# A change to a kernel

A Trainium2 kernel in raw Bass. Each change is traced through the code before it is run; then its result is given, and at the end why.

## The inputs

From the reference program:

~~~python
D_MODEL = 2048
BATCH = 1
SEQ = 256
DEPTH = 2
N_META = 16
N_A = DEPTH // 2
N_B = DEPTH - N_A
HG_KDIM = 128
HG_HEADS = D_MODEL // HG_KDIM
HG_FDIM = HG_HEADS * HG_KDIM
HG_VDIM = D_MODEL // HG_HEADS
CHUNK = 64
FOX_HEADS = 16
FOX_HDIM = D_MODEL // FOX_HEADS
Q_BLOCK = 128
EPS = 1e-6
MASK_VALUE = -1e30
DEPTH_2 = 1
D_MIX = D_MODEL
CONV_CH = D_MIX // 2
HEAD_DIM = 64
N_Q_HEADS = (D_MIX - CONV_CH) // HEAD_DIM
N_KV_HEADS = 2
GQA_GROUP = N_Q_HEADS // N_KV_HEADS
ATTN_CH = N_Q_HEADS * HEAD_DIM
KV_CH = N_KV_HEADS * HEAD_DIM
IN_COLS = 2 * CONV_CH + ATTN_CH + 2 * KV_CH
CONV_K = 31
WINDOW = 128
BLOCK = 128
ROT_DIM = HEAD_DIM // 4
ROPE_THETA = 500000.0
N_KEYS = 128
N_EXPERTS = N_KEYS * N_KEYS
PEER_HEADS = 8
PEER_KEY_DIM = 256
PEER_HALF = PEER_KEY_DIM // 2
PEER_TOPK = 16
PEER_CHUNK = 128
_drawn_inputs = setup_inputs
def setup_inputs(seed=0):
    out = dict(first_inputs(seed))
    for name, value in second_inputs(seed + 1).items():
        if name != "x":
            out[name + "_2"] = value
    return out
def setup_inputs(seed=0):
    import zlib
    import numpy as np
    out = dict(_drawn_inputs(seed))
    spreads = {}
    factors = {'gamma_lb': 3.989,
     'a_out_norm': 2.921,
     'kv_norm': 5.494,
     'fox_b_f': 3.08,
     'fox_k_norm': 7.097,
     'b_norm': 5.394,
     'b_q_norm': 7.122,
     'norm1_g_2': 9.299,
     'conv_ln_g_2': 28.96,
     'conv_ln_b_2': 30.04,
     'q_norm_g_2': 31.841,
     'k_norm_g_2': 32.836,
     'attn_sinks_2': 57.656,
     'norm2_g_2': 21.488,
     'b_in_2': 8.0,
     'conv_dw_b_2': 8.0}
    for name, (base, spread) in spreads.items():
        noise = np.random.default_rng([zlib.crc32(name.encode()), seed]).standard_normal(out[name].shape)
        drawn = base * np.exp(spread * noise) if base else spread * noise
        out[name] = __import__('jax').numpy.asarray(drawn.astype(out[name].dtype))
    for name, factor in factors.items():
        out[name] = (out[name] * factor).astype(out[name].dtype)
    return out
~~~

## The kernel

This version passes the check below. Parts that the changes do not touch are left out, as marked.

~~~python
from contextlib import ExitStack
import numpy as np
import concourse.bass as bass
from concourse import mybir
ALU = mybir.AluOpType
ACT = mybir.ActivationFunctionType
F32 = mybir.dt.float32
F32R = mybir.dt.float32r
BF16 = mybir.dt.bfloat16
U32 = mybir.dt.uint32
I32 = mybir.dt.int32
AX_X = mybir.AxisListType.X
P = 128
D = 2048
KT = D // P
META = 16
SEQ = 256
L = META + SEQ
# ... lines 19 to 28 left out
TOPK = 16
# ... lines 30 to 43 left out
TILES = T_PEERQ + 2 * PEER_HEADS
SUBKEYS = 128
SEGS = 2
SEG = SUBKEYS // SEGS
T_U = [TILES + 2 * SEG * n for n in range(SEGS)]
T_V = [t + SEG for t in T_U]
TILES_ALL = TILES + 2 * SUBKEYS
STEP = 8
PARAMS = {}
# ... lines 53 to 60 left out
CONSTS = {}
# ... lines 62 to 72 left out
def constants():
    c = np.zeros((P, N_CONSTS), np.float32)
    def put(name, a):
        at, n = CONSTS[name]
# ... lines 77 to 83 left out
    for base in (0, HD):
# ... lines 85 to 117 left out
def static(v):
    return isinstance(v, int)
def need(eng, sem, value):
    if not static(value) or value > 0:
        eng.wait_ge(sem, value)
def within(i, n):
    return not static(i) or 0 <= i < n
class Chain:
    def __init__(self, eng, sem):
        self.eng, self.sem, self.base, self.n = eng, sem, 0, 0
    def link(self, ins):
        ins.then_inc(self.sem, 1)
        self.n += 1
        self.eng.wait_ge(self.sem, self.base + self.n)
    def run(self, body, full, count, tail):
        for i in range(full + 1):
            before = self.n
            body(i)
        per = self.n - before
        total = self.base + self.n
        with self.eng.Fori(full + 1, count) as i:
            self.base, self.n = total + (i - (full + 1)) * per, 0
            body(i)
            assert self.n == per
        self.base, self.n = total + (count - full - 1) * per, 0
        for i in range(count, count + tail):
            body(i)
class Named:
    pass
class Tile:
    def __init__(self, base, i, s):
        self.q = (base + s) % 4
        self.m = i + (base + s) // 4
        self.n = 4 * self.m + self.q
    def next(self):
        t = Tile.__new__(Tile)
        t.q = (self.q + 1) % 4
        t.m = self.m + (self.q == 3)
        t.n = self.n + 1
        return t
def build(nc, hT_in, params_in, consts_in, masks_in, pos_in, keys_in, w_in, u_in, v_in, out):
    with ExitStack() as ctx:
        def sem(name):
            return ctx.enter_context(nc.semaphore(name))
        def tensor(stack, name, shape, dt=F32, **kw):
            return stack.enter_context(nc.sbuf_tensor(name, shape, dt, **kw))
        params = tensor(ctx, "params", [P, N_PARAMS])
        consts = tensor(ctx, "consts", [P, N_CONSTS])
        rinv = tensor(ctx, "rinv", [P, L])
# ... lines 167 to 171 left out
        whi = tensor(ctx, "whi", [P, 4, D // 2], F32R)
        wlo = tensor(ctx, "wlo", [P, 4, D // 2], F32R)
        hT = tensor(ctx, "hT", [P, KT, L])
        xb = (tensor(ctx, "xb_hi", [P, KT, L], F32R), tensor(ctx, "xb_lo", [P, KT, L], F32R))
        innermost = ExitStack()
        xa = (tensor(innermost, "xa_hi", [P, KT, L], F32R), tensor(innermost, "xa_lo", [P, KT, L], F32R))
        bank = [ctx.enter_context(nc.psum_tensor(f"bank{i}", [P, 512], F32)) for i in range(8)]
# ... lines 179 to 182 left out
                tensor(st, "g_" + name, [P, L]) for name in ("qr", "fr", "vr", "zr", "qs", "fg", "kk", "zs", "sq_q",
                                                             "sq_f", "sq_z", "logf", "cum", "dmid", "dlast", "e_mid",
                                                             "e_nmid", "e_cum", "e_last", "qi", "ki", "qe", "ks",
                                                             "osq", "lnv", "rn", "on", "mm"))
# ... lines 187 to 219 left out
        with ExitStack() as st:
# ... lines 221 to 231 left out
            with ExitStack() as s2:
                c.side = tensor(s2, "c_side", [P, 8, SEQ])
# ... lines 234 to 241 left out
            c.stat = tensor(st, "c_stat", [P, 2, 16])
            c.posi = tensor(st, "c_posi", [P, SEQ], I32)
        innermost.close()
        e = Named()
# ... lines 246 to 268 stand in the diff
            r.keys = tensor(st, "r_keys", [P, 2 * PEER_HEADS, P])
            r.qT = tensor(st, "r_qT", [P, SEQ])
            r.work = tensor(st, "r_work", [P, GROUPS, SEQ])
            r.top = tensor(st, "r_top", [P, GROUPS, 2, TOPK])
# ... lines 273 to 283 left out
        def par(name, j=0, n=1, rows=P):
            at = PARAMS[name][0]
            return params[0:rows, bass.ds(at + j, n)]
        def con(name, rows=P):
            at, n = CONSTS[name]
            return consts[0:rows, at:at + n]
        token_at = {nc.scalar: 0, nc.vector: 0, nc.gpsimd: 0}
        def lone(eng):
            token_at[eng] = (token_at[eng] + 1) % 8
            k = 8 * list(token_at).index(eng) + token_at[eng]
            if eng is nc.scalar:
                eng.activation(token[:, k:k + 1], con("one"), ACT.Copy)
            elif eng is nc.vector:
                eng.memset(token[:, k:k + 1], 0.0)
            else:
                eng.tensor_tensor(token[:, k:k + 1], con("one"), con("one"), ALU.add)
        def at3(t, j, cols=slice(None)):
            return t[:, bass.ds(j, 1), cols]
        def one3(ap):
            return ap.rearrange("p (a n) -> p a n", a=1)
# ... lines 304 to 306 left out
        w_lo_done = [sem("w_lo_done0"), sem("w_lo_done1")]
        halves_done = sem("halves_done")
        evacuated = sem("evacuated")
# ... lines 310 to 323 left out
        def split_hi(act, t):
            act.wait_ge(w_loaded[t.q], 16 * t.m + 16)
            for half in range(2):
                need(act, halves_done, 2 * t.n + half - 3)
                act.activation(whi[:, (2 * t.q + half) % 4, :], raw[:, t.q, half * 1024:(half + 1) * 1024],
                               ACT.Copy).then_inc(w_hi_done, 1)
        def split_lo(eng, t, half):
            eng.wait_ge(w_hi_done, 2 * t.n + half + 1)
            slot = (2 * t.q + half) % 4
            eng.tensor_tensor(wlo[:, slot, :], raw[:, t.q, half * 1024:(half + 1) * 1024],
                              whi[:, slot, :].bitcast(F32), ALU.subtract).then_inc(w_lo_done[half], 1)
        def project(te, t, x, cols, skipped=0):
            n = cols.stop - cols.start
            need(te, evacuated, t.n - 1 - skipped)
            ps = bank[t.q % 2][:, 0:n]
            for half in range(2):
                te.wait_ge(w_lo_done[half], t.n + 1)
                if static(t.n) and t.n in FIRST:
                    te.wait_ge(x_split, SPLITS[t.n] - (8 if half == 0 else 0))
                slot = (2 * t.q + half) % 4
                for k in range(8):
                    kk = half * 8 + k
                    hi, lo = whi[:, slot, k * P:(k + 1) * P], wlo[:, slot, k * P:(k + 1) * P]
# ... lines 347 to 349 left out
                last.then_inc(halves_done, 1)
        def landed(eng, t):
            eng.wait_ge(halves_done, 2 * t.n + 2)
# ... lines 353 to 363 left out
        def out_tensor(te, ch, spec):
            base, x, cols, _, _, _ = spec
            n = cols.stop - cols.start
            if base not in FIRST:
                te.wait_ge(x_split, SPLITS[base])
            def body(i):
                for s in range(4):
                    project(te, Tile(base, i, s), x, slice(0, n))
            ch.run(body, 0, KT // 4, 0)
            te.wait_ge(sq_added, ADDED_BEFORE[base] + KT)
            te.wait_ge(root_done, {T_AOUT: 1, T_BOUT: 2, T_WOUT: 3}[base])
            te.matmul(SUM[:, 0:n], con("ones"), root[:, 0:n], start=True, stop=True).then_inc(sum_done, 1)
        def out_scalar(act, ch, spec):
            base, _, cols, gain, y, _ = spec
            n = cols.stop - cols.start
            def body(i):
                for s in range(4):
# ... lines 381 to 383 left out
                    if within(j - 1, KT):
                        act.wait_ge(evacuated, t.n)
# ... lines 386 to 395 left out
            act.wait_ge(sum_done, SUM_BEFORE[base] + 1)
# ... lines 397 to 400 left out
        def out_vector(ve, ch, spec, halves):
            base, _, cols, gain, y, nroot = spec
            n = cols.stop - cols.start
            def body(i):
                for s in range(4):
                    j, t = out_steps(base, i, s)
                    if within(j - 1, KT):
                        ve.wait_ge(halves_done, 2 * t.n)
                        ve.tensor_tensor(at3(hT, j - 1, cols), one3(bank[(t.q + 3) % 4 % 2][:, 0:n]),
                                         at3(hT, j - 1, cols), ALU.add).then_inc(evacuated, 1)
# ... lines 411 to 413 left out
                    if within(j - 1, KT):
                        ve.wait_ge(x_hi_done, SPLITS[base] + j)
                        ve.scalar_tensor_tensor(at3(y[1], j - 1, slice(0, n)), at3(hT, j - 1, cols),
                                                par(gain, j - 1), at3(y[0], j - 1, slice(0, n)).bitcast(F32),
                                                ALU.mult, ALU.subtract).then_inc(x_split, 1)
                        ve.wait_ge(sq_done, SQ_BEFORE[base] + j)
                        if static(j) and j == 1:
                            ins = ve.tensor_copy(root[:, 0:n], sq2[:, 0, 0:n])
                        else:
                            ve.wait_ge(sq_added, ADDED_BEFORE[base] + j - 1)
# ... lines 424 to 427 left out
            ve.wait_ge(w_lo_done[0], base + 1)
            ch.run(body, 1, 4, 1)
            ve.wait_ge(root_done, ROOT_AFTER[base])
            ve.reciprocal(rinv[:, 0:n], root[:, 0:n]).then_inc(rinv_done, 1)
        ROOT_AFTER = {T_AOUT: 2, T_BOUT: 3, T_WOUT: 4}
        def out_pool(po, ch, spec, halves):
            base = spec[0]
            def body(i):
                for s in range(4):
                    for half in halves:
                        split_lo(po, Tile(base, i, s).next(), half)
# ... lines 439 to 462 left out
        B_VT, B_KT, B_AT, B_DS, B_O = bank[3], bank[4], bank[5], bank[6], bank[7]
# ... lines 464 to 471 left out
        def hgrn_tensor(te, ch):
# ... lines 473 to 480 left out
            def body(h):
# ... lines 482 to 485 left out
                if within(h - 2, HEADS):
                    te.wait_ge(osq_done, h - 1)
                    te.matmul(SUM[:, 0:L], con("ones"), g.osq[:], start=True, stop=True).then_inc(osum_done, 1)
                if within(p, HEADS):
                    te.wait_ge(evacuated, 4 * p + 3)
# ... lines 491 to 493 left out
                    te.transpose(B_VT[0:META, 2 * P:3 * P], g.vr[:, 0:META], con("ident")).then_inc(vT_done, 1)
# ... lines 495 to 509 left out
                if within(p, HEADS):
# ... lines 511 to 516 left out
                    for chs in ((0, 1, 3), (2, 4)):
                        for c_ in chs:
                            cs, rows, n = span(c_)
                            if c_ < NCH:
                                ds = te.matmul(B_DS[:, c_ * P:(c_ + 1) * P], g.kst[rows, n, :], g.v[rows, n, :],
# ... lines 522 to 693 left out
            def body(h):
                for s in range(4):
                    split_lo(po, Tile(T_HGRN, h, s).next(), 1)
# ... lines 697 to 704 left out
            def body(i):
                for u in range(2):
                    h = 2 * i + u
                    if within(h, HEADS):
                        project(te, Tile(T_KV, i, 2 * u), xa, cols_all)
                        project(te, Tile(T_KV, i, 2 * u + 1), xa, cols_all)
                        te.wait_ge(ksq_done, h + 1)
                        need(te, krn_done, h)
                        if static(h) and h == 0:
                            te.wait_ge(root_done, 2)
                        te.matmul(SUM[:, 0:L], con("ones"), f.ksq[:], start=True, stop=True).then_inc(ksum_done, 1)
# ... lines 716 to 791 left out
            def body(i):
                for s in range(4):
                    split_lo(po, Tile(T_KV, i, s).next(), 1)
# ... lines 795 to 943 left out
            def body(i):
                for u in range(2):
                    h = 2 * i + u
                    if within(h, HEADS):
                        split_lo(po, Tile(T_QZ, i, 2 * u).next(), 1)
                    if within(h - 1, HEADS):
                        need(po, scores_done, h - 1)
                        po.tensor_tensor(f.LA[:], f.LF[:], con_onehot(h - 1).broadcast_to([P, SEQ]), ALU.mult).then_inc(aug_done, 1)
                        need(po, pt_done, h - 1)
                        po.tensor_copy(one3(f.vs[:]), at3(f.vT, h - 1)).then_inc(vs_done, 1)
                    if within(h, HEADS):
                        split_lo(po, Tile(T_QZ, i, 2 * u + 1).next(), 1)
                    if static(h) and h == HEADS:
                        break
# ... lines 958 to 970 left out
            def body(i):
                for s in range(4):
                    project(te, Tile(T_CONV, i, s), xb, slice(0, SEQ))
            ch.run(body, 0, CONV_T // 2, 0)
        def conv_scalar(act, ch):
            def body(i):
                for u in range(2):
                    j = 2 * i + u
                    if within(j, CONV_T):
                        split_hi(act, Tile(T_CONV, i, 2 * u).next())
                    if within(j - 1, CONV_T):
                        act.wait_ge(evacuated, Tile(T_CONV, i, 2 * u).n)
                        need(act, hconv_done, j - 1)
                        act.activation(c.sg[:], c.gr[:], ACT.Sigmoid, bias=par("b_in", CONV_T + j - 1))\
                            .then_inc(csig_done, 1)
                    if within(j, CONV_T):
                        split_hi(act, Tile(T_CONV, i, 2 * u + 1).next())
                    if within(j - 1, CONV_T):
                        side_products(act, j)
# ... lines 990 to 1058 left out
            def body(i):
                for s in range(4):
                    for half in range(2):
                        split_lo(po, Tile(T_CONV, i, s).next(), half)
                    if s % 2 and within(2 * i + s // 2 - 1, CONV_T):
                        side_sum(po, 2 * i + s // 2)
# ... lines 1065 to 1067 left out
        S = Named()
# ... lines 1069 to 1148 left out
        def swa_scalar(act, ch):
            for s in range(NSLOT + 6):
# ... lines 1151 to 1171 left out
                if s == 3:
                    act.wait_ge(S.mean, 1)
                    act.activation(c.mu[:], B_TB[:, 0:SEQ], ACT.Copy, scale=1.0 / (CONV_T * P)).then_inc(S.mu, 1)
# ... lines 1175 to 1187 left out
                if s - 2 in CONV_SLOTS:
                    k = CONV_SLOTS.index(s - 2)
                    act.wait_ge(S.cm, k + 1)
                    act.activation(xa[0][:, k, 0:SEQ], c.cm[:], ACT.Copy).then_inc(x_hi_done, 1)
# ... lines 1192 to 1205 left out
                if 0 <= j < NQ:
                    act.wait_ge(evacuated, T_SWQ + j + 1)
# ... lines 1208 to 1223 left out
                if s in CONV_SLOTS:
# ... lines 1225 to 1227 left out
                    act.activation(c.ar[:], c.kr[:], ACT.Ln, bias=con("one")).then_inc(S.cy, 1)
                j = s - 8
                if 0 <= j < NQ:
                    act.wait_ge(S.m, j + 1)
                    act.activation(xa[0][:, CONV_T + j, 0:SEQ], c.mm[:], ACT.Copy).then_inc(x_hi_done, 1)
        CONV_SLOTS = [6 + k for k in range(CONV_T)]
        def swa_vector(ve, ch):
            xcount = [0]
            def lo_part(tile_k, src):
                xcount[0] += 1
                ve.wait_ge(x_hi_done, SPLITS[T_CONV] + xcount[0])
                ve.tensor_tensor(xa[1][:, tile_k, 0:SEQ], src, xa[0][:, tile_k, 0:SEQ].bitcast(F32),
                                 ALU.subtract).then_inc(x_split, 1)
            for s in range(NSLOT + 6):
                t = Tile(T_SWK, 0, s)
                if s == 0:
# ... lines 1244 to 1246 left out
                    ve.tensor_tensor(c.gr[:], proj_ps(tp, SEQ), rinv[:, 0:SEQ], ALU.mult).then_inc(evacuated, 1)
# ... lines 1248 to 1260 left out
                if s == 1:
                    landed(ve, Tile(T_SWK, 0, 0))
                    ve.tensor_tensor(c.kr[:], proj_ps(Tile(T_SWK, 0, 0), SEQ), rinv[:, 0:SEQ], ALU.mult)\
                        .then_inc(evacuated, 1)
# ... lines 1265 to 1268 left out
                if s == 2:
                    landed(ve, Tile(T_SWV, 0, 0))
                    ve.tensor_tensor(c.vr[:], proj_ps(Tile(T_SWV, 0, 0), SEQ), rinv[:, 0:SEQ], ALU.mult)\
                        .then_inc(evacuated, 1)
# ... lines 1273 to 1277 left out
                if 0 <= j < NQ:
# ... lines 1279 to 1281 left out
                    ve.tensor_tensor(c.qr[:], proj_ps(tq, SEQ), rinv[:, 0:SEQ], ALU.mult).then_inc(evacuated, 1)
# ... lines 1283 to 1307 left out
                if s == 3:
# ... lines 1309 to 1311 left out
                    ve.tensor_tensor(c.cv[:], c.cv[:], one3(c.mu[:]).broadcast_to([P, CONV_T, SEQ]),
                                     ALU.subtract).then_inc(S.cen, 1)
# ... lines 1314 to 1355 left out
        def rotary(ve, ch, src, dst, done):
            ve.tensor_tensor(dst[:], src[:], c.cos[:], ALU.mult)
            ch.link(ve.tensor_tensor(c.t1[:], B_RO[:, 0:SEQ], c.sin[:], ALU.mult))
            ve.tensor_tensor(dst[:], dst[:], c.t1[:], ALU.add).then_inc(done, 1)
        S.q_f_k = sem("s_k_f")
        c.csqs = [c.csq[:], c.acc[:]]
        c.cys = [c.cy[:], c.sg[:]]
        S.soft, S.csig = sem("s_soft"), sem("s_csig")
# ... lines 1364 to 1373 left out
        def route_tensor(te, ch):
            te.wait_ge(rinv_done, 3)
            def body(i):
                for s in range(4):
                    j, t = 4 * i + s, Tile(T_PEERQ, i, s)
                    if within(j, 16):
                        project(te, t, xb, slice(0, SEQ))
                    if within(j - 1, 16):
                        te.wait_ge(evacuated, t.n)
                        need(te, R.top, j - 2)
                        for n in range(2):
                            last = te.matmul(one3(B_SUB[(s - 1) % 2][:, n * P:(n + 1) * P]),
                                             r.qT[:, n * P:(n + 1) * P], at3(r.keys, j - 1), start=True, stop=True)
                        last.then_inc(R.sub, 1)
                    if static(j) and j == 16:
                        break
            ch.run(body, 1, 4, 1)
        def route_scalar(act, ch):
            def body(i):
# ... lines 1393 to 1398 stand in the diff
            def head(h):
                for n in range(GROUPS):
                    cand3 = r.cand[:, n, :].rearrange("p (a b) -> p a b", a=TOPK)
                    last = ve.tensor_tensor(
                        cand3, r.top[:, n, 0, :].rearrange("p (a b) -> p a b", b=1).broadcast_to([P, TOPK, TOPK]),
                        r.top[:, n, 1, :].rearrange("p (a b) -> p a b", a=1).broadcast_to([P, TOPK, TOPK]), ALU.add)
# ... lines 1405 to 1410 left out
                iota = con("iota")[:, 0:TOPK].rearrange("p (a b) -> p a b", a=1).broadcast_to([P, TOPK, TOPK])
                for w in range(2):
                    for n in range(GROUPS):
                        last = ve.tensor_tensor(
                            r.oh[:, n, :, :],
                            r.cf[:, w, n, :].rearrange("p (a b) -> p a b", b=1).broadcast_to([P, TOPK, TOPK]),
# ... lines 1417 to 1428 left out
            def body(i):
                for s in range(4):
                    j, t = 4 * i + s, Tile(T_PEERQ, i, s)
                    if within(j, 16):
                        landed(ve, t)
                        need(ve, R.sub, j)
                        ve.tensor_tensor(r.qT[:], proj_ps(t, SEQ), rinv[:, 0:SEQ], ALU.mult).then_inc(evacuated, 1)
# ... lines 1436 to 1453 left out
            ve.tensor_tensor(g4, g4, rs.broadcast_to([P, GROUPS * PEER_HEADS, TOPK]), ALU.mult).then_inc(R.soft, 1)
            ve.wait_ge(R.soft, 3)
        def top16(ve, ch, src, val, idx, tile=None):
# ... lines 1457 to 1467 left out
            if tile is None:
# ... lines 1469 to 1474 left out
        def route_pool(po, ch):
            po.wait_ge(w_lo_done[0], T_PEERQ + 1)
            def body(i):
                for s in range(4):
                    for half in range(2):
                        split_lo(po, Tile(T_PEERQ, i, s).next(), half)
# ... lines 1481 to 1487 stand in the diff
        STEPS = SEQ // STEP
        def slots_tensor(te, ch):
            te.wait_ge(R.soft, 3)
            te.wait_ge(R.top, 16)
            for w, src in enumerate((e.e1, e.e2, e.gate)):
                for n in range(GROUPS):
                    last = te.transpose(bank[3 + w // 2][:, (w % 2 * GROUPS + n) * P:(w % 2 * GROUPS + n + 1) * P],
                                        src[:, n, :], con("ident"))
            last.then_inc(slots_tr, 1)
        def slots_scalar(act, ch):
# ... lines 1498 to 1618 stand in the diff
            te.wait_ge(evacuated, T_V[g_] - g_ * SEG)
            for b in range(8):
                te.matmul(bank[b][:].rearrange("p (a b) -> p a b", a=2), zeros_l, xb[0][:, 0:2, 0:SEQ], start=True,
                          stop=False)
            def body(i):
                for s in range(4):
                    j, t = 4 * i + s, Tile(T_V[g_], i, s)
                    te.wait_ge(coef_split, j + 1 + g_ * SEG)
                    final = static(j) and j == SEG - 1
                    for half in range(2):
                        te.wait_ge(w_lo_done[half], t.n + 1)
                        slot = (2 * t.q + half) % 4
                        for k in range(8):
                            kk = half * 8 + k
                            ps = bank[kk // 2][:, kk % 2 * SEQ:(kk % 2 + 1) * SEQ]
                            hi, lo = whi[:, slot, k * P:(k + 1) * P], wlo[:, slot, k * P:(k + 1) * P]
                            te.matmul(ps, hi, e.coef_hi[:, s % 2, :], start=False, stop=False)
# ... lines 1636 to 1638 left out
                        last.then_inc(halves_done, 1)
            ch.run(body, 0, SEG // 4 - 1, 1)
        def down_scalar(act, ch, g_):
            def coef_hi(j, b):
                act.activation(one3(e.coef_hi[:, b, :]), at3(e.coef, j), ACT.Copy).then_inc(coef_hi_done, 1)
            act.wait_ge(coef_done, SEG * (g_ + 1))
            coef_hi(0, 0)
            def body(i):
                for s in range(4):
                    j, t = 4 * i + s, Tile(T_V[g_], i, s)
                    if within_all(t.next(), i):
                        split_hi(act, t.next())
                    if within(j + 1, SEG):
                        act.wait_ge(halves_done, 2 * t.n)
                        lone(act)
                        coef_hi(j + 1, (s + 1) % 2)
            ch.run(body, 0, SEG // 4 - 1, 1)
        def down_vector(ve, ch, g_):
            def coef_lo(j, b):
                ve.wait_ge(coef_hi_done, j + 1 + g_ * SEG)
                ve.tensor_tensor(one3(e.coef_lo[:, b, :]), at3(e.coef, j), one3(e.coef_hi[:, b, :].bitcast(F32)),
                                 ALU.subtract).then_inc(coef_split, 1)
            coef_lo(0, 0)
            def body(i):
# ... lines 1663 to 1676 stand in the diff
        def _(sp):
            sp.dma_start(params[:], params_in).then_inc(inputs_in, 16)
            sp.dma_start(consts[:], consts_in).then_inc(inputs_in, 16)
            for k in range(4):
                sp.dma_start(hT[:, 4 * k:4 * k + 4, :], hT_in[:, 4 * k:4 * k + 4, :]).then_inc(inputs_in, 16)
                if k == 0:
                    sp.dma_start(raw[:, 0, :], w_in[0]).then_inc(w_loaded[0], 16)
            sp.dma_start(g.mask[:], masks_in[:, 0:TAB_H]).then_inc(inputs_in, 16)
            for q in range(1, 4):
                sp.dma_start(raw[:, q, :], w_in[q]).then_inc(w_loaded[q], 16)
            def weights(n0, n1, source):
                def load(q, m):
                    n = 4 * m + q
                    for half in range(2):
                        sp.wait_ge(w_lo_done[half], n - 3)
                    sp.dma_start(raw[:, q, :].rearrange("p (a b) -> p a b", a=1),
# ... lines 1693 to 1696 left out
                if n1 // 4 > n0 // 4:
                    with sp.Fori(n0 // 4, n1 // 4) as m:
                        for q in range(4):
                            load(q, m)
                for n in range(n1 // 4 * 4, n1):
                    load(n % 4, n // 4)
            weights(4, TILES, lambda n: w_in[bass.ds(n, 1)].rearrange("a p c -> p a c"))
            for g_ in range(SEGS):
                weights(T_U[g_], T_V[g_],
                        lambda n: u_in[bass.ds(n - T_U[g_] + g_ * SEG, 1)].rearrange("a p c -> p a c"))
                weights(T_V[g_], T_V[g_] + SEG, lambda n: v_in[:, bass.ds(n - T_V[g_] + g_ * SEG, 1), :])
            for b in range(8):
                sp.wait_ge(flushed, 8 * (SEGS - 1) + b + 1)
                sp.dma_start(out[:, 2 * b:2 * b + 2, :], hT[:, 2 * b:2 * b + 2, cols_q]).then_inc(stored, 16)
            sp.wait_ge(stored, 16 * 8)
        @block.tensor
        def _(te):
            ch = Chain(te, pool_chain)
            te.wait_ge(preset, 1)
            hgrn_tensor(te, ch)
            out_tensor(te, ch, OUT[0])
            kv_tensor(te, ch)
            qz_tensor(te, ch)
            out_tensor(te, ch, OUT[1])
            conv_tensor(te, ch)
            swa_tensor(te, ch)
# ... lines 1723 to 1731 stand in the diff
        def _(act):
            ch = Chain(act, act_chain)
            hgrn_scalar(act, ch)
            out_scalar(act, ch, OUT[0])
# ... lines 1736 to 1740 left out
            act.dma_start(c.mask[:], masks_in[:, TAB_H + MASK_F:]).then_inc(masks_c, 16)
            act.dma_start(c.posi[:], pos_in.partition_broadcast(P)).then_inc(masks_c, 16)
            conv_scalar(act, ch)
            swa_scalar(act, ch)
# ... lines 1745 to 1753 stand in the diff
        def _(ve):
            ch = Chain(ve, dve_chain)
            hgrn_vector(ve, ch)
# ... lines 1757 to 1762 left out
            conv_vector(ve, ch)
            ve.wait_ge(masks_c, 32)
            swa_vector(ve, ch)
# ... lines 1766 to 1774 stand in the diff
            hgrn_pool(po, ch)
            out_pool(po, ch, OUT[0], (1,))
            kv_pool(po, ch)
            qz_pool(po, ch)
            out_pool(po, ch, OUT[1], (1,))
            conv_pool(po, ch)
# ... lines 1781 to 1790 stand in the diff
    a = {k: np.asarray(v) for k, v in inputs.items()}
    def cols(v):
        return v.reshape(-1, P).T
    def tiles(w):
        n = w.shape[1] // P
        return w.reshape(KT, P, n, P).transpose(2, 1, 0, 3).reshape(n, P, D)
# ... lines 1797 to 1815 left out
    def put(name, v):
        at, n = PARAMS[name]
# ... lines 1818 to 1853 left out
~~~

## The check

Each version is built for the chip and then run in the instruction-level simulator with its race detector on. The run must end, and the outputs must be finite and agree with the reference within bounds. A version can fail by a data race, a semaphore race, a deadlock, NaN or inf, wrong values, a read of memory that it has not written, or a refusal by the build. The simulator fills memory that was never written with NaN and refuses most reads of bytes that still belong to an earlier tile.

## Change 1, to the kernel above

~~~diff
--- before.py
+++ after.py
@@ -246,23 +246,26 @@
         e.slots = tensor(ctx, "e_slots", [P, 2, SEQ], BF16)
         e.slot_gate = root[:, 0:SEQ]
         e.gates = tensor(ctx, "e_gates", [P, 3, SEQ], BF16)
-        e.iota = tensor(ctx, "e_iota", [P, SUBKEYS], BF16)
+        SPREAD_BYTES = STEP * (SUBKEYS + SUBKEYS // 2 + 4 * SEG)
         with ExitStack() as st:
-            e.row = tensor(st, "e_row", [P, 2, STEP, SUBKEYS], BF16)
-            e.one = tensor(st, "e_one", [P, 2, STEP, SEG], BF16)
-            e.col = tensor(st, "e_col", [P, 2, 3, STEP, SEG], BF16)
-            e.rest = tensor(st, "e_rest", [P, 2, SEQ])
+            e.iota_rep = tensor(st, "e_iota_rep", [P, SUBKEYS, STEP], BF16)
+            e.row = tensor(st, "e_row", [P, 2, SUBKEYS, STEP], BF16)
+            e.one = tensor(st, "e_one", [P, 2, SEG, STEP], BF16)
+            e.col = tensor(st, "e_col", [P, 2, 3, SEG, STEP], BF16)
+            with ExitStack() as s2:
+                e.hid = tensor(s2, "e_hid", [P, 2, SEQ])
+                e.act = tensor(s2, "e_act", [P, 2, SEQ])
+            with ExitStack() as s2:
+                e.coef_hi = tensor(s2, "e_coef_hi", [P, 2, SEQ], F32R)
+                e.coef_lo = tensor(s2, "e_coef_lo", [P, 2, SEQ], F32R)
+            with ExitStack() as s2:
+                e.rest = tensor(s2, "e_rest", [P, 2, SEQ])
         with ExitStack() as st:
-            e.hid = tensor(st, "e_hid", [P, 2, SEQ])
-            e.act = tensor(st, "e_act", [P, 2, SEQ])
-            e.coef_hi = tensor(st, "e_coef_hi", [P, 2, SEQ], F32R)
-            e.coef_lo = tensor(st, "e_coef_lo", [P, 2, SEQ], F32R)
-        with ExitStack() as st:
-            st.enter_context(nc.sbuf_tensor("e_skip", [P, STEP * (SUBKEYS + 4 * SEG) + 2 * SEQ], F32))
+            st.enter_context(nc.sbuf_tensor("e_skip", [P, SPREAD_BYTES + 4 * SEQ], F32))
             e.coef = tensor(st, "e_coef", [P, SEG, SEQ])
         r = Named()
         with ExitStack() as st:
-            st.enter_context(nc.sbuf_tensor("r_skip", [P, STEP * (SUBKEYS + 4 * SEG) + 2 * SEQ], F32))
+            st.enter_context(nc.sbuf_tensor("r_skip", [P, SPREAD_BYTES + 4 * SEQ], F32))
             e.e1 = tensor(st, "e_e1", [P, GROUPS, SLOTS])
             e.e2 = tensor(st, "e_e2", [P, GROUPS, SLOTS])
             e.gate = tensor(st, "e_gate", [P, GROUPS, SLOTS])
@@ -1393,6 +1396,8 @@
                 for s in range(4):
                     split_hi(act, Tile(T_PEERQ, i, s).next())
             ch.run(body, 0, 4, 0)
+            for j in range(UP_FIRST[0]):
+                split_hi(act, Tile(T_U[0], j // 4, j % 4).next())
             act.wait_ge(R.soft, 1)
             act.activation(e.gate[:], e.gate[:], ACT.Exp).then_inc(R.soft, 1)
         def route_vector(ve, ch):
@@ -1481,7 +1486,7 @@
             ch.run(body, 0, 4, 0)
         slots_tr, slots_in = sem("slots_tr"), sem("slots_in")
         one_set, cols_set = sem("one_set"), sem("cols_set")
-        rows_set, spread, spread_in = sem("rows_set"), sem("spread"), sem("spread_in")
+        spread, spread_in = sem("spread"), sem("spread_in")
         gelu_done, coef_done = sem("gelu_done"), sem("coef_done")
         coef_hi_done, coef_split = sem("coef_hi_done"), sem("coef_split")
         flushed, stored = sem("flushed"), sem("stored")
@@ -1498,121 +1503,179 @@
             act.wait_ge(slots_tr, 1)
             act.activation(e.slots[:], bank[3][:].rearrange("p (a b) -> p a b", a=2), ACT.Copy)
             act.activation(e.slot_gate, bank[4][:, 0:SEQ], ACT.Copy).then_inc(slots_in, 1)
-        def spread_tensor(te, ch, g_):
-            def body(i):
-                for b in range(2):
-                    q = 2 * i + b + g_ * STEPS
-                    te.wait_ge(rows_set, q + 1)
-                    te.wait_ge(cols_set, q + 1)
-                    need(te, spread_in, q - 1)
-                    if g_ and static(i) and i == 0:
-                        te.wait_ge(flushed, 8 * g_)
-                    for k in range(STEP):
-                        ps = bank[3 + b][:, k * SEG:(k + 1) * SEG]
-                        for w in range(3):
-                            last = te.matmul(ps, e.row[:, b, k, :], e.col[:, b, w, k, :], start=(w == 0), stop=(w == 2))
-                    last.then_inc(spread, 1)
-            ch.run(body, 0, STEPS // 2, 0)
-        def spread_vector(ve, ch, g_):
-            ve.wait_ge(slots_in, 1)
-            if g_:
-                ve.wait_ge(halves_done, 2 * (T_V[g_ - 1] + SEG))
-            if g_ == 0:
-                ve.tensor_copy(e.iota[:], con("iota"))
-                ch.link(ve.tensor_copy(e.gates[:, 0, :], e.slot_gate))
-                ch.link(ve.tensor_tensor(e.rest[:, 0, :], e.slot_gate, e.gates[:, 0, :], ALU.subtract))
-                ch.link(ve.tensor_copy(e.gates[:, 1, :], e.rest[:, 0, :]))
-                ch.link(ve.tensor_tensor(e.rest[:, 1, :], e.rest[:, 0, :], e.gates[:, 1, :], ALU.subtract))
-                ch.link(ve.tensor_copy(e.gates[:, 2, :], e.rest[:, 1, :]))
-            def body(i):
-                for b in range(2):
-                    q = 2 * i + b
-                    need(ve, spread, q + g_ * STEPS - 1)
-                    need(ve, cols_set, q + g_ * STEPS - 1)
-                    ve.tensor_tensor(e.one[:, b, :, :], mine_of(g_), per_token(e.slots[:, 1, bass.ds(q * STEP, STEP)]),
-                                     ALU.is_equal).then_inc(one_set, 1)
-                    ve.tensor_tensor(e.row[:, b, :, :],
-                                     e.iota[:].rearrange("p (a b) -> p a b", a=1).broadcast_to([P, STEP, SUBKEYS]),
-                                     e.slots[:, 0, bass.ds(q * STEP, STEP)].rearrange("p (a b) -> p a b", b=1)
-                                     .broadcast_to([P, STEP, SUBKEYS]), ALU.is_equal)
-                    ve.wait_ge(one_set, q + 1 + g_ * STEPS)
-                    ve.tensor_tensor(e.col[:, b, 0, :, :], e.one[:, b, :, :],
-                                     per_token(e.gates[:, 0, bass.ds(q * STEP, STEP)]), ALU.mult).then_inc(rows_set, 1)
-            ch.run(body, 0, STEPS // 2, 0)
-        def per_token(ap):
-            return ap.rearrange("p (a b) -> p a b", b=1).broadcast_to([P, STEP, SEG])
-        def mine_of(g_):
-            return e.iota[:, g_ * SEG:(g_ + 1) * SEG].rearrange("p (a b) -> p a b", a=1)\
-                .broadcast_to([P, STEP, SEG])
-        def spread_pool(po, ch, g_):
-            def body(i):
-                for b in range(2):
-                    q = 2 * i + b
-                    po.wait_ge(one_set, q + 1 + g_ * STEPS)
-                    for w in (1, 2):
-                        last = po.tensor_tensor(e.col[:, b, w, :, :], e.one[:, b, :, :],
-                                                per_token(e.gates[:, w, bass.ds(q * STEP, STEP)]), ALU.mult)
-                    last.then_inc(cols_set, 1)
-            ch.run(body, 0, STEPS // 2, 0)
-        def spread_scalar(act, ch, g_):
-            if g_:
-                act.wait_ge(coef_split, SEG * g_)
-            def body(i):
-                for b in range(2):
-                    q = 2 * i + b
-                    act.wait_ge(spread, q + g_ * STEPS + 1)
-                    lone(act)
-                    act.activation(e.coef[:, :, bass.ds(q * STEP, STEP)],
-                                   bank[3 + b][:].rearrange("p (c e) -> p e c", c=STEP), ACT.Copy)\
-                        .then_inc(spread_in, 1)
-            ch.run(body, 0, STEPS // 2, 0)
+        AHEAD = 12
+        S_BANKS = (bank[3], bank[4])
+        UP_BANKS = (0, 1, 2, 5)
+        def up_ps(j, s=None):
+            if s is not None or j < 8:
+                half = 0 if s is not None else j // 4
+                b = UP_BANKS[j % 4 if s is None else s]
+            else:
+                b, half = 6 + (j - 8) // 2, j % 2
+            return bank[b][:, half * SEQ:(half + 1) * SEQ]
+        UP_FIRST = (3, 0)
+        STEPS_A_TILE = 4
+        def steps_of(g_, j):
+            k = j - UP_FIRST[g_]
+            return range(k * STEPS_A_TILE, (k + 1) * STEPS_A_TILE) if 0 <= k < STEPS // STEPS_A_TILE else ()
+        def late_of(g_, j):
+            start = UP_FIRST[g_] + STEPS // STEPS_A_TILE
+            done = lambda i: 0 if i < start else min(4 * (i - start + 1), i)
+            return range(done(j - 1), done(j))
+        def spread_step(te, g_, q):
+            b, at = q % 2, q + g_ * STEPS
+            te.wait_ge(cols_set, at + 1)
+            need(te, spread_in, at - 1)
+            if g_ and q < 2:
+                te.wait_ge(flushed, 8 * (g_ - 1) + 4 + b)
+            for k in range(STEP):
+                ps = S_BANKS[b][:, k * SEG:(k + 1) * SEG]
+                for w in range(3):
+                    last = te.matmul(ps, e.row[:, b, :, k], e.col[:, b, w, :, k], start=(w == 0), stop=(w == 2))
+            last.then_inc(spread, 1)
+        def up_project(te, t, ps):
+            for half in range(2):
+                te.wait_ge(w_lo_done[half], t.n + 1)
+                slot = (2 * t.q + half) % 4
+                for k in range(8):
+                    kk = half * 8 + k
+                    hi, lo = whi[:, slot, k * P:(k + 1) * P], wlo[:, slot, k * P:(k + 1) * P]
+                    te.matmul(ps, hi, xb[0][:, kk, 0:SEQ], start=(kk == 0), stop=False)
+                    te.matmul(ps, hi, xb[1][:, kk, 0:SEQ], start=False, stop=False)
+                    last = te.matmul(ps, lo, xb[0][:, kk, 0:SEQ], start=False, stop=(kk == KT - 1))
+                last.then_inc(halves_done, 1)
         def up_tensor(te, ch, g_):
-            te.wait_ge(spread_in, STEPS * (g_ + 1))
-            def body(i):
+            for j in range(16):
+                if j == UP_FIRST[0] and g_ == 0:
+                    slots_tensor(te, ch)
+                t = Tile(T_U[g_], j // 4, j % 4)
+                if j >= AHEAD:
+                    te.wait_ge(evacuated, T_U[g_] - g_ * SEG + j - AHEAD + 1)
+                elif g_:
+                    b = UP_BANKS[j % 4] if j < 8 else 6 + (j - 8) // 2
+                    te.wait_ge(flushed, 8 * (g_ - 1) + b + 1)
+                elif j < 2:
+                    te.wait_ge(evacuated, t.n - 1)
+                up_project(te, t, up_ps(j, j % 4 if j >= AHEAD else None))
+                for q in steps_of(g_, j):
+                    spread_step(te, g_, q)
+            with te.Fori(4, SEG // 4) as i:
                 for s in range(4):
-                    project(te, Tile(T_U[g_], i, s), xb, slice(0, SEQ), g_ * SEG)
-            ch.run(body, 0, SEG // 4, 0)
+                    t = Tile(T_U[g_], i, s)
+                    te.wait_ge(evacuated, t.n - g_ * SEG - 3)
+                    up_project(te, t, up_ps(0, s))
+        def spread_in_of(act, g_, q):
+            act.wait_ge(spread, q + g_ * STEPS + 1)
+            act.activation(e.coef[:, :, q * STEP:(q + 1) * STEP],
+                           S_BANKS[q % 2][:].rearrange("p (c e) -> p e c", c=STEP), ACT.Copy).then_inc(spread_in, 1)
+        def gelu(act, g_, j, b):
+            act.wait_ge(evacuated, T_U[g_] - g_ * SEG + j + 1)
+            need(act, coef_done, j - 1 + g_ * SEG)
+            act.activation(e.act[:, b, :], e.hid[:, b, :], ACT.Gelu).then_inc(gelu_done, 1)
         def up_scalar(act, ch, g_):
+            for j in range(16):
+                if j == UP_FIRST[0] and g_ == 0:
+                    slots_scalar(act, ch)
+                if g_ or j >= UP_FIRST[0]:
+                    split_hi(act, Tile(T_U[g_], j // 4, j % 4).next())
+                if j == 0 and g_:
+                    act.wait_ge(coef_split, SEG * g_)
+                for q in steps_of(g_, j):
+                    spread_in_of(act, g_, q)
+                for k in late_of(g_, j):
+                    gelu(act, g_, k, k % 2)
             def body(i):
                 for s in range(4):
                     j, t = 4 * i + s, Tile(T_U[g_], i, s)
                     if within(j, SEG):
                         split_hi(act, t.next())
-                    if within(j - 1, SEG):
-                        act.wait_ge(evacuated, t.n - g_ * SEG)
-                        need(act, coef_done, j - 2 + g_ * SEG)
-                        act.activation(e.act[:, (s + 1) % 2, :], e.hid[:, (s + 1) % 2, :], ACT.Gelu)\
-                            .then_inc(gelu_done, 1)
+                    act.wait_ge(evacuated, t.n - g_ * SEG)
+                    need(act, coef_done, j - 2 + g_ * SEG)
+                    act.activation(e.act[:, (s + 1) % 2, :], e.hid[:, (s + 1) % 2, :], ACT.Gelu)\
+                        .then_inc(gelu_done, 1)
                     if static(j) and j == SEG:
                         break
-            ch.run(body, 0, SEG // 4, 1)
+            with act.Fori(4, SEG // 4) as i:
+                body(i)
+            body(SEG // 4)
+        def operands(ve, g_, q):
+            b, at = q % 2, q + g_ * STEPS
+            now = slice(q * STEP, (q + 1) * STEP)
+            need(ve, spread, at - 1)
+            ve.tensor_tensor(e.one[:, b, :, :], e.iota_rep[:, g_ * SEG:(g_ + 1) * SEG, :],
+                             per_column(e.slots[:, 1, now], SEG), ALU.is_equal).then_inc(one_set, 1)
+            ve.tensor_tensor(e.row[:, b, :, :], e.iota_rep[:], per_column(e.slots[:, 0, now], SUBKEYS), ALU.is_equal)
+            ve.wait_ge(one_set, at + 1)
+            for w in range(3):
+                last = ve.tensor_tensor(e.col[:, b, w, :, :], e.one[:, b, :, :], per_column(e.gates[:, w, now], SEG),
+                                        ALU.mult)
+            last.then_inc(cols_set, 1)
+        def per_column(ap, n):
+            return one3(ap).broadcast_to([P, n, STEP])
+        def gate_parts(ve, ch):
+            ve.wait_ge(slots_in, 1)
+            ve.tensor_copy(e.iota_rep[:], con("iota").rearrange("p (a b) -> p a b", b=1)
+                           .broadcast_to([P, SUBKEYS, STEP]))
+            ch.link(ve.tensor_copy(e.gates[:, 0, :], e.slot_gate))
+            ch.link(ve.tensor_tensor(e.rest[:, 0, :], e.slot_gate, e.gates[:, 0, :], ALU.subtract))
+            ch.link(ve.tensor_copy(e.gates[:, 1, :], e.rest[:, 0, :]))
+            ch.link(ve.tensor_tensor(e.rest[:, 1, :], e.rest[:, 0, :], e.gates[:, 1, :], ALU.subtract))
+            ch.link(ve.tensor_copy(e.gates[:, 2, :], e.rest[:, 1, :]))
+        def both_lo(ve, t):
+            for half in range(2):
+                split_lo(ve, t, half)
+        def hidden(ve, g_, j):
+            ve.wait_ge(halves_done, 2 * (T_U[g_] + j + 1))
+            need(ve, gelu_done, j - 1 + g_ * SEG)
+            ve.tensor_tensor(e.hid[:, j % 2, :], up_ps(j, j % 4 if j >= AHEAD else None), rinv[:, 0:SEQ],
+                             ALU.mult).then_inc(evacuated, 1)
+        def gated(ve, g_, j):
+            ve.wait_ge(gelu_done, j + 1 + g_ * SEG)
+            ve.tensor_tensor(at3(e.coef, j), one3(e.act[:, j % 2, :]), at3(e.coef, j), ALU.mult)\
+                .then_inc(coef_done, 1)
         def up_vector(ve, ch, g_):
-            ve.wait_ge(w_lo_done[0], T_U[g_] + 1)
-            ve.wait_ge(spread_in, STEPS * (g_ + 1))
+            if g_ == 0:
+                gate_parts(ve, ch)
+                for half in range(2):
+                    ve.wait_ge(w_lo_done[half], T_U[0] + UP_FIRST[0] + 1)
+            else:
+                for q in steps_of(g_, 0)[:2]:
+                    operands(ve, g_, q)
+                flush(ve, g_ - 1)
+            for j in range(16):
+                steps, late = steps_of(g_, j), late_of(g_, j)
+                for q in steps[:2]:
+                    if q >= 2 or g_ == 0:
+                        operands(ve, g_, q)
+                if g_ or j >= UP_FIRST[0]:
+                    both_lo(ve, Tile(T_U[g_], j // 4, j % 4).next())
+                for q in steps[2:]:
+                    operands(ve, g_, q)
+                for n, k in enumerate(late):
+                    if n == 0:
+                        ve.wait_ge(spread_in, STEPS * (g_ + 1))
+                    hidden(ve, g_, k)
+                    if n:
+                        gated(ve, g_, k - 1)
+                if late:
+                    gated(ve, g_, late[-1])
             def body(i):
                 for s in range(4):
                     j, t = 4 * i + s, Tile(T_U[g_], i, s)
-                    if within(j - 1, SEG):
-                        ve.wait_ge(halves_done, 2 * t.n)
-                        need(ve, gelu_done, j - 2 + g_ * SEG)
-                        ve.tensor_tensor(e.hid[:, (s + 1) % 2, :], bank[(t.q + 3) % 4 % 2][:, 0:SEQ], rinv[:, 0:SEQ],
-                                         ALU.mult).then_inc(evacuated, 1)
+                    ve.wait_ge(halves_done, 2 * t.n)
+                    need(ve, gelu_done, j - 2 + g_ * SEG)
+                    ve.tensor_tensor(e.hid[:, (s + 1) % 2, :], up_ps(0, (s + 3) % 4), rinv[:, 0:SEQ],
+                                     ALU.mult).then_inc(evacuated, 1)
                     if within(j, SEG):
-                        split_lo(ve, t.next(), 0)
-                    if within(j - 1, SEG):
-                        ve.wait_ge(gelu_done, j + g_ * SEG)
-                        ve.tensor_tensor(at3(e.coef, j - 1), one3(e.act[:, (s + 1) % 2, :]), at3(e.coef, j - 1),
-                                         ALU.mult).then_inc(coef_done, 1)
+                        both_lo(ve, t.next())
+                    ve.wait_ge(gelu_done, j + g_ * SEG)
+                    ve.tensor_tensor(at3(e.coef, j - 1), one3(e.act[:, (s + 1) % 2, :]), at3(e.coef, j - 1),
+                                     ALU.mult).then_inc(coef_done, 1)
                     if static(j) and j == SEG:
                         break
-            ch.run(body, 0, SEG // 4, 1)
-        def lo_pool(po, ch, base, count):
-            def body(i):
-                for s in range(4):
-                    t = Tile(base, i, s).next()
-                    if within_all(t, i):
-                        split_lo(po, t, 1)
-            ch.run(body, 0, count // 4 - 1, 1)
+            with ve.Fori(4, SEG // 4) as i:
+                body(i)
+            body(SEG // 4)
         def within_all(t, i):
             return not static(i) or t.n < TILES_ALL
         def down_tensor(te, ch, g_):
@@ -1663,14 +1726,15 @@
                 for s in range(4):
                     j, t = 4 * i + s, Tile(T_V[g_], i, s)
                     if within_all(t.next(), i):
-                        split_lo(ve, t.next(), 0)
+                        both_lo(ve, t.next())
                     if within(j + 1, SEG):
                         coef_lo(j + 1, (s + 1) % 2)
             ch.run(body, 0, SEG // 4 - 1, 1)
+        def flush(ve, g_):
             ve.wait_ge(halves_done, 2 * (T_V[g_] + SEG))
             for b in range(8):
                 h2 = hT[:, 2 * b:2 * b + 2, cols_q]
-                ve.wait_ge(flushed, 8 * g_)
+                need(ve, flushed, 8 * g_)
                 ve.tensor_tensor(h2, bank[b][:].rearrange("p (a b) -> p a b", a=2), h2, ALU.add).then_inc(flushed, 1)
         IN_ALL = 16 * 7
         @block.sync
@@ -1723,9 +1787,7 @@
             out_tensor(te, ch, OUT[2])
             te.wait_ge(masks_r, 16)
             route_tensor(te, ch)
-            slots_tensor(te, ch)
             for g_ in range(SEGS):
-                spread_tensor(te, ch, g_)
                 up_tensor(te, ch, g_)
                 down_tensor(te, ch, g_)
         @block.scalar
@@ -1745,9 +1807,7 @@
             out_scalar(act, ch, OUT[2])
             act.dma_start(r.keys[:], keys_in).then_inc(masks_r, 16)
             route_scalar(act, ch)
-            slots_scalar(act, ch)
             for g_ in range(SEGS):
-                spread_scalar(act, ch, g_)
                 up_scalar(act, ch, g_)
                 down_scalar(act, ch, g_)
         @block.vector
@@ -1766,9 +1826,9 @@
             out_vector(ve, ch, OUT[2], (0,))
             route_vector(ve, ch)
             for g_ in range(SEGS):
-                spread_vector(ve, ch, g_)
                 up_vector(ve, ch, g_)
                 down_vector(ve, ch, g_)
+            flush(ve, SEGS - 1)
         @block.gpsimd
         def _(po):
             ch = Chain(po, pool_chain)
@@ -1781,10 +1841,9 @@
             swa_pool(po, ch)
             out_pool(po, ch, OUT[2], (1,))
             route_pool(po, ch)
-            for g_ in range(SEGS):
-                spread_pool(po, ch, g_)
-                lo_pool(po, ch, T_U[g_], SEG)
-                lo_pool(po, ch, T_V[g_], SEG)
+            for j in range(UP_FIRST[0]):
+                for half in range(2):
+                    split_lo(po, Tile(T_U[0], j // 4, j % 4).next(), half)
 def kernel(**inputs):
     import concourse.bacc as bacc
     from concourse.bass_utils import run_bass_kernel_spmd
~~~

### Trace

1. Hunks in order.
 - Buffers: `e.iota` goes. `e.iota_rep` is added, and `e.row`/`e.one`/`e.col` are laid out token-last. `e.hid`+`e.act`, `e.coef_hi`+`e.coef_lo` and `e.rest` share one address range through three `s2` stacks. The skip becomes `SPREAD_BYTES + 4 * SEQ`.
 - `route_scalar`: splits three further tiles. `rows_set` is dropped.
 - Spread and up: merged, with spread on banks 3 and 4, and up on 0, 1, 2, 5, 6 and 7 in 256-column halves, twelve tiles ahead.
 - Vector takes both lo halves. `down_vector` does likewise, and `flush` is split off.
 - Engine blocks: slots calls move into `up_*`. Pool keeps only tiles 1 to 3.

2. Skip size. `iota_rep` is 128·8·2 = 2048 B, `row` 4096, `one` 2048 and `col` 6144: 14336 B = 3584 words. `SPREAD_BYTES` = 8·(128+64+256) = 3584. The shared range is 4·256 words, so `e.coef` starts just past it.

3. Space. The top of this stack grows by 4096 B, and `e.iota` returns 256. The visible large parts (`whi`, `wlo`, `hT`, `xb`, a four-slot `raw`, the 83968 B spread-plus-coef stack) come to about 201 KiB of the roughly 208 usable. `N_PARAMS`, `N_CONSTS`, `root` and `sq2` are left out, so the total cannot be formed. This stays a risk and is not a finding.

4. Does the shared range collide at up → down? `coef_hi(0, 0)` follows `act.wait_ge(coef_done, SEG * (g_ + 1))`. The 64th `coef_done` is attached to the read of `e.act`, which itself waited for `gelu_done`, the read of `e.hid`. `coef_lo` waits on `coef_hi_done`. On the way back, `flush(ve, 0)` waits `halves_done` for the last down tile before any `hid` write, and the gelu waits on `evacuated`. `e.rest` is finished by the linked chain in `gate_parts`. That range is ordered.

5. Split hand-over. Route loops reach tile T_U (T_U[0] = T_PEERQ + 16). `route_scalar` and Pool do T_U+1..3. Vector first waits `w_lo_done` ≥ T_U + 4 on both halves, so increments from the two engines cannot mix. `split_hi` of tile 3, half 1, needs tile 1 finished, and Tensor runs tiles 0..2 before `slots_tensor` waits on `R.soft`. No cycle arises.

6. Spread operands. `operands` for q = 2 waits `spread` ≥ 1, so step 0 has left buffer 0. `e.row` lies between `one` and `col` on one FIFO engine, and `cols_set` rides on the last `col` write, so dropping `rows_set` loses nothing. `one` → `col` has the `one_set` wait. The last step, q = 31, falls at j = 3+7 = 10 in segment 0 and j = 7 in segment 1. Bank 3/4 reuse has `spread_in` ≥ at−1, and segment 1 adds `flushed` 4 and 5, the counts for banks 3 and 4.

7. `e.coef` writes. In segment 0 they follow `slots_tr`, so the `e1`/`e2`/`gate` reads are complete. In segment 1, `coef_split` ≥ 64 precedes them. `gated` follows `spread_in` ≥ 32·(g+1). Closed.

8. First up tiles. j = 0 waits `evacuated` ≥ T_U−1, leaving the last route tile possibly unread. It sits in bank 1 if T_U is even. T_U's value and `B_SUB`'s banks are not printed, so nothing is claimed.

9. Half banks: can Tensor write one half of a bank while Vector reads the other? The Trainium skill's PSUM page states that two engines in the same bank × quadrant collide even on disjoint columns, and that the hardware does not arbitrate.
 Segment 1: start = 0+8 = 8, so `late_of` gives j=8: 0..3; j=9: 4..7; j=10: 8, 9; j=11: 10. Tiles 10 and 11 are the two halves of bank 7 (`6 + (j - 8) // 2`).
 Vector at j = 10 runs `both_lo` for tile 11, then hidden 8 and 9. At j = 11 it runs `both_lo` for tile 12, then `hidden(10)`, a read of bank 7 columns 0..255 behind `halves_done` ≥ 2·(T_U+11), meaning tile 10 is done.
 Tensor's tile 11 writes bank 7 columns 256..511. For 8 ≤ j < 12 its wait is only `flushed` ≥ 8 for bank 7, plus `w_lo_done` for tile 11, raised at j = 10.

10. Does the split before it order `hidden(10)` after tile 11? Tile 12's half 1 needs `halves_done` ≥ 2·12+1−3 = 22 relative to the segment, which is tiles 0..10. Tile 11 is not included. In the other direction, tile 11 does not wait for tile 10's evacuation. Nothing orders the pair, and tile 10 finishing both enables the read and frees Tensor to begin tile 11. Its 48 matmuls make overlap likely.

11. Tiles 8 and 9 for contrast: hidden 8 is at j = 10, after `both_lo` of tile 11, which needs count 20, so tiles 0..9 are done. Bank 6 closes there.

12. Segment 0: start = 11. At j = 11 Vector reads 0..3, at j = 12 it reads 4..7. Tensor's tile 12 goes to bank 0 half 0 after `evacuated` ≥ T_U+1, i.e. tile 0 only. Vector's `hidden(4)` reads bank 0 half 1. Before it comes `both_lo` of tile 13, needing count 24: tiles 0..11, not tile 12. Tile 4's own `halves_done` passed long before, and gelu 3 does not wait on tile 12. So the write of bank 0 and the read of bank 0 are again unordered, earlier in the run. `start=True` clears bits but not tile 4's data, so the values themselves would survive.

13. Remaining loop. Tile 16 waits `evacuated` ≥ T_U+13, so tile 12 has left its bank. Vector's first dynamic trip reads tile 15 with parity 1. `body(16)` has j = 64, evacuates tile 63 and breaks. `down_tensor` waits for all 64. `flush(ve, SEGS - 1)` gives the counts the store waits for. No deadlock appears.

14. Operands. Strided bf16 `e.row[:, b, :, k]` and `e.col` are SBUF matmul inputs with partitions in dim 0. `per_column` broadcasts by a middle step of zero. Nothing refuses them.

15. Weighing. The buffers and semaphore counts hold. What remains is the bank sharing of steps 9 to 12, a same-bank Tensor write and Vector read with no edge, first met at bank 0 in segment 0 and again at bank 7 in segment 1. The columns are disjoint, so a detector that compares only bytes would let it through. Space is the second, smaller risk. The forecast is a PSUM bank conflict.

Verdict before the run: it fails with a data race (chance of passing: 42 in 100).

### Result

The version failed with a data race.

~~~text
PsumBankConflict: PSUM bank conflict (core 0): DVE READ(bank0) and the earlier PE WRITE(bank0) both use PSUM bank 0, partitions 0-31, and nothing orders them: the earlier instruction is PE instruction #12789 and engine DVE is only synchronized with PE instructions through #12749.
Prior Instruction I-7453 :  PE Matmult out=[dt.float32@bank0_set:[[512, 128], [1, 256]]] in=[dt.float32r@xb_hi_set+3536:[[4352, 128], [1, 256]], dt.float32r@whi_set+3712:[[4096, 128], [1, 128]]] start_tensor_calc=False stop_tensor_calc=False tile_size=(128, 128) tile_position=(0, 0) 
Current Instruction I-17790 : DVE TensorTensor wait:S[gelu_done]>=3 out=[dt.float32@e_hid_set:[[512, 128], [1, 256]]] in=[dt.float32@bank0_set+256:[[512, 128], [1, 256]], dt.float32@rinv_set:[[272, 128], [1, 256]]] op=AluOpType.mult  update:S[evacuated]++1
~~~

## Trying a fix

Step 12 found this: the DVE read of `bank0_set+256`, waiting `gelu_done`>=3, is `hidden(4)`; PE #12789, at `xb_hi_set+3536`, is the 40th matmul of tile 12. DVE is synchronized through #12749, where tile 11 ends. Bank 7, steps 9 and 10, needs its own edge.

~~~diff
--- before.py
+++ after.py
@@ -1551,5 +1551,5 @@
                 t = Tile(T_U[g_], j // 4, j % 4)
                 if j >= AHEAD:
-                    te.wait_ge(evacuated, T_U[g_] - g_ * SEG + j - AHEAD + 1)
+                    te.wait_ge(evacuated, T_U[g_] - g_ * SEG + j - 7)
                 elif g_:
                     b = UP_BANKS[j % 4] if j < 8 else 6 + (j - 8) // 2
@@ -1626,5 +1626,5 @@
                 split_lo(ve, t, half)
         def hidden(ve, g_, j):
-            ve.wait_ge(halves_done, 2 * (T_U[g_] + j + 1))
+            ve.wait_ge(halves_done, 2 * (T_U[g_] + j + 1 + (j in (8, 10))))
             need(ve, gelu_done, j - 1 + g_ * SEG)
             ve.tensor_tensor(e.hid[:, j % 2, :], up_ps(j, j % 4 if j >= AHEAD else None), rinv[:, 0:SEQ],
~~~

Tiles 12 to 15 now wait until tiles 4 to 7, the second halves of their banks, are evacuated. `hidden(8)` and `hidden(10)` wait for their bank partner. No cycle arises: `both_lo` of tile 13 needs only tile 11, so `hidden(4)` can precede tile 12, and tile 11's lo parts precede `hidden(10)`. No space changes. A later fault, in the dynamic loops or segment 1, remains the risk. Chance of passing: 85 in 100.

The patched version passed the check.

The pass bears out that the wider `evacuated` wait orders bank 0's halves. The patch cures the fault, though it was not run on a chip. In segment 0, tiles 12 and 13 can no longer start before tiles 4 and 5 are evacuated. Tiles 14 and 15 already could not start before tiles 6 and 7 were, because Vector makes their lo parts after `hidden(7)`. In segment 1 `hidden(10)` can no longer overlap tile 11. No run tested that second edit alone. For tile 8 it adds no order: `both_lo` of tile 11 already implies tile 9 is done.

## Why change 1 failed

The deciding rule is in the message and on the Trainium skill's PSUM page: two engines in one bank × quadrant need an order, even at disjoint columns. Previously each up tile had a whole bank to itself, banks 0 and 1 in turn, guarded by `need(te, evacuated, t.n - 1 - skipped)`. A chip can be harmed if the two overlap: by that page, such a collision raises an error and readers mostly get wrong data.

The trace in hindsight. The forecast was right, and step 12 decided it.

Step 3 is false: "about 201 KiB"; the listed parts sum to 201728 B, which is 197 KiB. Step 12 is false in "the values themselves would survive": the PSUM page says colliding readers mostly get wrong data, disjoint columns included.

Step 8 is false in "leaving the last route tile possibly unread": `route_tensor` at j = 16 runs `te.wait_ge(evacuated, t.n)`, so every route tile is out. The banks of `B_SUB` are in left-out lines, so for them the pass answers.

Steps 9 and 10, `hidden(10)` against tile 11 in bank 7, recount correctly, but the failing run stopped before segment 1 and the patched version orders that pair. Its pass also shows that space sufficed, which step 3 could not total because of left-out lines.

To carry over. When a change packs two matmul outputs into the same quadrants of one PSUM bank, check that each half's read by another engine is ordered, one way or the other, against the other half's write, and that the bank's next write is ordered against both reads, not only against the read of the half that it overwrites.
